# A change to a kernel

A Trainium2 kernel in Tile. Each change is traced through the code before it is run; then its result is given, and at the end why.

## The inputs

From the reference program:

~~~python
D_MODEL = 1024
BATCH = 1
SEQ = 512
DEPTH = 2
HEAD_DIM = 64
ROPE_DIMS = HEAD_DIM // 4
ROPE_THETA = 500000.0
Q_BLOCK = 128
CONV_W = 3
CONV_WIDTH = 512
DIFF_HEADS = 4
DIFF_V_DIM = 2 * HEAD_DIM
NSA_HEADS = 8
NSA_GROUPS = 2
NSA_HPG = NSA_HEADS // NSA_GROUPS
CMP_BLOCK = 32
CMP_STRIDE = 16
SEL_BLOCK = 64
SEL_TOPK = 16
N_LOCAL_SEL = 2
WINDOW = 512
PHI_HIDDEN = 128
BRANCH_WIDTH = 512
N_BRANCHES = 3
D_FF = 2816
ALPHA = (2 * DEPTH) ** 0.25
BETA = (8 * DEPTH) ** -0.25
LN_EPS = 1e-5
NEG = -1e30
BIG = 1e30
COL_SIZES = (CONV_WIDTH, CONV_WIDTH, CONV_WIDTH,
             DIFF_HEADS * 2 * HEAD_DIM, DIFF_HEADS * 2 * HEAD_DIM, DIFF_HEADS * DIFF_V_DIM,
             NSA_HEADS * HEAD_DIM, 6 * NSA_GROUPS * HEAD_DIM, N_BRANCHES * NSA_HEADS,
             N_BRANCHES * D_MODEL)
D_IN = sum(COL_SIZES)
SPLIT_POINTS = tuple(int(c) for c in np.cumsum(COL_SIZES)[:-1])
N_MIXERS = 2
N_A_LAYERS = (DEPTH + 1) // 2
N_B_LAYERS = DEPTH // 2
RMS_EPS = 1e-6
def setup_inputs(seed=0):
    out = dict(first_inputs(seed))
    for name, value in second_inputs(seed + 1).items():
        if name != "x":
            out[name + "_2"] = value
    return out
def setup_inputs(seed=0):
    import zlib
    import numpy as np
    out = dict(_drawn_inputs(seed))
    spreads = {}
    factors = {'diff_lambda': 2.957,
     'diff_subln': 6.569,
     'ffn_conv_b': 3.234,
     'a_gate_b_2': 8.0,
     'b_w1_2': 8.0,
     'b_w2_2': 8.0,
     'b_a0_2': 3.055,
     'b_a1_2': 3.023,
     'b_a2_2': 3.154,
     'b_gn_b_2': 8.0,
     'nsa_cmp_pos': 4.416,
     'a_conv_b_2': 3.256,
     'a_b_out_2': 3.48}
    for name, (base, spread) in spreads.items():
        noise = np.random.default_rng([zlib.crc32(name.encode()), seed]).standard_normal(out[name].shape)
        drawn = base * np.exp(spread * noise) if base else spread * noise
        out[name] = __import__('jax').numpy.asarray(drawn.astype(out[name].dtype))
    for name, factor in factors.items():
        out[name] = (out[name] * factor).astype(out[name].dtype)
    return out
~~~

## The kernel

This version passes the check below. Parts that the changes do not touch are left out, as marked.

~~~python
import math
from contextlib import ExitStack, contextmanager
import numpy as np
import concourse.bass as bass
import concourse.tile as tile
from concourse import mybir
F32 = mybir.dt.float32
F32R = mybir.dt.float32r
I32 = mybir.dt.int32
AF = mybir.ActivationFunctionType
OP = mybir.AluOpType
AX = mybir.AxisListType
S = 512
D = 1024
NT = 4
# ... lines 16 to 23 left out
        self.tiles, self.n = tiles, n
# ... lines 25 to 47 left out
HP = np.concatenate([np.arange(h * 64, h * 64 + 64) for h in (0, 4, 1, 5, 2, 6, 3, 7)])
class Cols:
    def __init__(self):
        self.parts, self.off, self.n = [], {}, 0
    def add(self, name, a):
        self.off[name] = (self.n, a.shape[1])
        self.parts.append(a)
        self.n += a.shape[1]
    def array(self):
        return np.ascontiguousarray(np.concatenate(self.parts, axis=1))
def const_cols():
# ... lines 59 to 61 left out
    c.add("ident", np.eye(128, dtype=np.float32))
    c.add("mask", np.where(k <= q, 0.0, NEG).astype(np.float32))
# ... lines 64 to 66 left out
    c.add("cmask", np.where(valid, 0.0, NEG).astype(np.float32).reshape(128, 128))
    c.add("cvalid", valid.astype(np.float32).reshape(128, 128))
    pos = np.arange(S, dtype=np.float32)
    inv = (np.float32(500000.0) ** (-np.arange(0, 16, 2, dtype=np.float32) / np.float32(16))).astype(np.float32)
    ang = pos[:, None] * inv[None, :]
    cs = np.cos(ang.astype(np.float64)).astype(np.float32)
    sn = np.sin(ang.astype(np.float64)).astype(np.float32)
    for nm, a in (("cos", cs), ("sin", sn)):
        a = np.concatenate([a, a], 1).reshape(NT, 128, 16).transpose(1, 0, 2).reshape(128, 64)
        c.add(nm, a)
    c.add("hsel", (np.arange(128)[:, None] // 64 == np.arange(2)[None, :]).astype(np.float32))
    return c
def rwkv_consts():
    c = Cols()
# ... lines 81 to 87 stand in the diff
    c = Cols()
    for l in range(2):
        for j in range(3):
            c.add(f"ca{l}{j}", col(p["conv_a_w"][l, j]))
            c.add(f"fc{l}{j}", col(p["ffn_conv_w"][l, j]))
        c.add(f"fb{l}", col(p["ffn_conv_b"][l]))
# ... lines 94 to 98 left out
    for nm, src in (("lcb", "a_conv_b"), ("bin", "a_b_in"), ("gb", "a_gate_b"), ("lam", "a_lambda"), ("w0", "b_w0"),
                    ("a0", "b_a0"), ("kk", "b_k_k"), ("ka", "b_k_a"), ("rk", "b_r_k"), ("gng", "b_gn_g"), ("gnb", "b_gn_b")):
        c.add(nm, col(g(src).reshape(-1)))
# ... lines 102 to 104 left out
def layout(p):
    a = {"x": np.ascontiguousarray(p["x"][0])}
    cc, vc = const_cols(), vec_cols(p)
    a["cst"], a["vec"] = cc.array(), vc.array()
# ... lines 109 to 111 left out
    for l in range(2):
        rows.append(np.concatenate([p["diff_lambda"][l].reshape(-1), np.tile(p["diff_subln"][l], 4),
                                    np.zeros(256, np.float32)]))
# ... lines 115 to 119 left out
    a["phi2"] = np.ascontiguousarray(np.concatenate([w2, w2], 3))
# ... lines 121 to 138 left out
    a["cst2"] = rwkv_consts()
# ... lines 140 to 146 left out
    a["wrwa"] = np.ascontiguousarray(np.concatenate([cols(g("b_w1")), cols(g("b_a1"))], 2)).reshape(1, 128, 1024)
    a["wrg1"] = np.ascontiguousarray(cols(g("b_g1"))).reshape(1, 128, 1024)
    tiles = lambda w: w.reshape(-1, 8, 128).transpose(1, 0, 2)
    a["wrl"] = np.ascontiguousarray(np.concatenate([tiles(g("b_w2")), tiles(g("b_a2"))], 1))
# ... lines 151 to 159 left out
    return a, cc.off, vc.off
class Core:
    def __init__(self, ctx, tc, I, out, coff, voff):
        self.tc, self.nc, self.I, self.out = tc, tc.nc, I, out
        nc = tc.nc
        P = lambda n: ctx.enter_context(tc.tile_pool(name=n, bufs=1))
        self.gb = self.sb = P("gb")
        self.nb, self.rp, self.cfg, self.nph = None, None, {}, 0
        self.wp = P("wp")
        self.ps = ctx.enter_context(tc.tile_pool(name="ps", bufs=1, space=bass.MemoryType.PSUM))
        self.dr = ctx.enter_context(tc.tile_pool(name="dr", bufs=1, space=bass.MemoryType.DRAM))
        self.coff, self.voff, self.led, self.kvd, self.open = coff, voff, {}, {}, []
        nco = sum(n for _, n in coff.values())
        nve = sum(n for _, n in voff.values())
        self.cst = self.gb.tile([128, nco], F32, name="cst")
        self.vec = self.sb.tile([128, nve], F32, name="vec")
        nc.sync.dma_start(self.cst, I["cst"])
        nc.gpsimd.dma_start(self.vec, I["vec"])
        self.ident = self.c("ident")
        self.ident_r = self.sb.tile([128, 128], F32R, name="ident_r")
        self.mask_r = self.sb.tile([128, 128], F32R, name="mask_r")
        nc.scalar.activation(self.ident_r, self.ident, AF.Copy)
        nc.scalar.activation(self.mask_r, self.c("mask"), AF.Copy)
        self.hsel = self.c("hsel")
    def c(self, n):
        o, w = self.coff[n]
        return self.cst[:, o:o + w]
    def v(self, n, j=None):
        o, w = self.voff[n]
        return self.vec[:, o:o + w] if j is None else self.vec[:, o + j:o + j + 1]
    def t(self, shape, tag, bufs, dt=F32, name=None):
        return self.sb.tile(shape, dt, tag=tag, bufs=self.cfg.get(tag, bufs), name=name or tag)
    def g(self, shape, tag, bufs, dt=F32, name=None):
        return self.gb.tile(shape, dt, tag=tag, bufs=bufs, name=name or tag)
    @contextmanager
    def phase(self, which="sb", **cfg):
        old = getattr(self, which), self.cfg
        self.nph += 1
        with self.tc.tile_pool(name=f"{which}{self.nph}", bufs=1, reuse_waits="tile") as p:
# ... lines 199 to 208 left out
    def banks(self, n):
        return [self.bank("mm") for _ in range(min(n, 3))] + [self.bank("av") for _ in range(n - 3)]
    def bank(self, tag):
        return self.ps.tile([128, 512], F32, tag=tag, bufs={"mm": 3, "av": 1, "sc": 2, "tr": 2}[tag], name=tag)
    def row(self, i, w=1024, o=0, tag=None):
        if tag:
            t = self.t([128, w], tag, 1, name="row")
        elif self.nb is not None:
            t = self.nb.tile([128, w], F32, tag="row", bufs=3, name="row")
# ... lines 218 to 221 left out
    def row_dma(self, t, i, w, o):
        src = self.I["rows"]
        self.late(self.nc.sync.dma_start(t, bass.AP(tensor=src.tensor, offset=src.offset + i * 1024 + o,
                                                    ap=[[0, 128], [1, w]])))
    def W(self, name, u):
        nc = self.nc
        w = self.I[name].shape[2]
        st = self.wp.tile([128, w], F32, tag="wst", bufs=2, name="wst")
        nc.sync.dma_start(st, self.I[name][u])
        hi = self.wp.tile([128, w], F32R, tag="whi", bufs=4, name="whi")
        lo = self.wp.tile([128, w], F32R, tag="wlo", bufs=3, name="wlo")
        nc.scalar.activation(hi, st, AF.Copy)
        nc.gpsimd.tensor_sub(lo, st, hi.bitcast(F32))
        return hi, lo
    def W_in(self, name, u, his, los):
        nc = self.nc
        st = self.wp.tile([128, 1024], F32, tag="wst", bufs=2, name="wst")
        nc.sync.dma_start(st, self.I[name][u])
        w = 1024 // len(his)
        for i, (hi, lo) in enumerate(zip(his, los)):
            s = slice(i * w, i * w + w)
            nc.scalar.activation(hi, st[:, s], AF.Copy)
# ... lines 244 to 250 left out
    def tokens(self, xT, units, evac, bank="mm"):
        mm = self.nc.tensor.matmul
        pss = self.banks(NT)
        for t in range(NT):
            ts = slice(t * 128, t * 128 + 128)
            for k, (hi, lo) in enumerate(units):
# ... lines 257 to 262 left out
        mm = self.nc.tensor.matmul
        mm(out, lh, rh, start=start, stop=False)
        mm(out, lh, rl, start=False, stop=False)
        return mm(out, ll, rh, start=False, stop=stop)
    def split(self, hi, lo, src, scale=1.0):
        nc = self.nc
        nc.scalar.activation(hi, src, AF.Copy, scale=scale)
        if scale == 1.0:
            nc.vector.tensor_sub(lo, src, hi.bitcast(F32))
        else:
            nc.vector.scalar_tensor_tensor(lo, src, scale, hi.bitcast(F32), op0=OP.mult, op1=OP.subtract)
    def lead(self, name, us, xT):
        w = [self.W(name, u) for u in us]
        pss = [self.bank("mm") for _ in us]
# ... lines 277 to 282 left out
        for u, ps in zip(us, pss):
            self.led[name, u] = ps
    def tmm(self, name, u, xT, n=512):
# ... lines 286 to 288 left out
        ps = self.bank("mm")
        nk = hi.shape[1] // 128
        for k in range(nk):
            s = slice(k * 128, k * 128 + 128)
            self.mm3(ps[:, :n], hi[:, s], lo[:, s], xT[k][0], xT[k][1], k == 0, k == nk - 1)
        return ps
    def nmm(self, name, u0, xT, evac, cb=512, nk=8, tail=1, toks=NT, t0=0, tag="mm", side=()):
        pss = self.banks(toks) if tag == "mm" else [self.bank(tag) for _ in range(toks)]
        nu = nk // 2
        units = []
        for kp in range(nu):
            units.append(self.W(name, u0 + kp))
# ... lines 301 to 308 left out
            for t, k2 in todo:
                hi, lo = units[k2]
                ts = slice(t * 128, t * 128 + 128)
                for kk in range(2):
# ... lines 313 to 319 left out
                    mm(o, xl, hi[:, s], start=False, stop=k == nk - 1)
                if k2 == nu - 1:
                    evac(t0 + t, pss[t][:, :cb])
    def rsqrt(self, v, n, iters=3):
# ... lines 324 to 330 left out
        for _ in range(iters):
# ... lines 332 to 335 left out
    def rs1(self, v, n=1.0):
# ... lines 337 to 343 left out
        for _ in range(3):
# ... lines 345 to 347 left out
    def to_T(self, src, xT, t):
        nc = self.nc
        ts = slice(t * 128, t * 128 + 128)
        for b in range(2):
            ps = self.bank("tr")
            for k in range(4):
                kk = (4 * b + k) * 128
                nc.tensor.transpose(ps[:, k * 128:k * 128 + 128], src[:, kk:kk + 128], self.ident)
            p3 = ps.rearrange("p (k t) -> p k t", k=4)
            self.split(xT[0][:, 4 * b:4 * b + 4, ts], xT[1][:, 4 * b:4 * b + 4, ts], p3)
    def big(self, shape, dt=F32R, name="big"):
        return self.g(shape, "big", 4, dt, name)
    def rows(self, name, n=1):
        return Rows([self.g([128, 1024], "x4", 4, name=name) for _ in range(4)], n)
# ... lines 362 to 371 left out
    def skew(self, gen=None):
        if gen is not None:
            self.open.append(gen)
# ... lines 375 to 378 left out
    def ln_fin(self, x, t, st, g, b, xT):
# ... lines 380 to 386 left out
        hs = [x[:, t, i * 512:i * 512 + 512] for i in range(2)]
        for i in range(1 if t == NT - 1 else 2):
            nc.scalar.activation(hs[i], hs[i], AF.Identity, bias=nm)
            nc.gpsimd.tensor_mul(hs[i], hs[i], g[:, i * 512:i * 512 + 512])
        rs = self.rs1(ve)
        yield
        if t == NT - 1:
            nc.vector.scalar_tensor_tensor(hs[1], hs[1], nm, g[:, 512:1024], op0=OP.add, op1=OP.mult)
        for i in range(2):
            nc.vector.scalar_tensor_tensor(hs[i], hs[i], rs, b[:, i * 512:i * 512 + 512], op0=OP.mult, op1=OP.add)
# ... lines 397 to 399 left out
    def rope(self, z, t, heads):
# ... lines 401 to 403 left out
        if len(shp) == 3:
            cb = cs.unsqueeze(1).to_broadcast(shp)
            sb = sn.unsqueeze(1).to_broadcast(shp)
        else:
            cb = cs.unsqueeze(1).unsqueeze(1).to_broadcast(shp)
            sb = sn.unsqueeze(1).unsqueeze(1).to_broadcast(shp)
# ... lines 410 to 416 left out
    def mixer(self, l, xT, x, xsrc):
# ... lines 418 to 421 left out
        for cb in range(2):
            def ev(t, ps, cb=cb):
                nc.scalar.activation(zkv[:, t, cb * 396:cb * 396 + 396], ps, AF.Copy)
            self.nmm(f"wkv{l}", cb * 4, xT, ev, cb=396)
        mT = self.mem_tiles(l)
        def evq(t, ps):
            nc.scalar.activation(zq[:, t, :], ps, AF.Copy)
        self.nmm(f"wq{l}", 0, xT, evq)
        gate = self.t([128, 24, NT], "gate", 1)
        kTh = [self.t([128, S], "k", 8, F32R, "kTh") for _ in range(2)]
        kTl = [self.t([128, S], "k", 8, F32R, "kTl") for _ in range(2)]
        V = [self.t([128, NT, 128], "k", 8, name="V") for _ in range(2)]
        for t in range(NT):
# ... lines 435 to 437 left out
            nc.scalar.activation(gt, zkv[:, t, 768:792], AF.Tanh, scale=0.5)
            nc.vector.tensor_scalar(gate[:, :, t], gt, 0.5, 0.5, op0=OP.mult, op1=OP.add)
        for kind in range(2):
# ... lines 441 to 443 left out
            for t in range(NT):
                o = (2 + 2 * kind) * 128
                nc.tensor.transpose(ps[:, t * 128:t * 128 + 128], zkv[:, t, o:o + 128], self.ident)
# ... lines 447 to 454 left out
        wphi = [[self.t([128, 512], "q", 8, name="wphi") for _ in range(4)] for _ in range(2)]
# ... lines 456 to 458 left out
        for a in range(2):
# ... lines 460 to 462 left out
            for t in range(NT):
                nc.tensor.transpose(ps[:, t * 128:t * 128 + 128], zkv[:, t, a * 128:a * 128 + 128], self.ident)
            for g in range(2):
                r = slice(64 * g, 64 * g + 64)
                nc.scalar.activation(KK[0:64, g, 0:512], ps[r], AF.Copy)
# ... lines 468 to 589 left out
        for w_, lst, tag, scale in ((0, dq, "q", 0.125), (1, dk, "k", 1.0)):
# ... lines 591 to 602 left out
        lr = self.row(8 + l, 256, tag="lr")
# ... lines 604 to 633 left out
        for h in range(4):
# ... lines 635 to 648 left out
            rr = self.rsqrt(ss, NT)
# ... lines 650 to 745 left out
    def ffn(self, l, x, xT, pre=None):
        nc = self.nc
        groups = [range(0, 8), range(8, 16), range(16, 22)]
        hs = {}
# ... lines 750 to 771 left out
        def down(gi):
            js = list(groups[gi])
            fin = gi == 2
            for cb in range(2):
                nu = len(js) // 2
                u0 = cb * 11 + js[0] // 2
# ... lines 778 to 787 left out
                if fin and cb == 1:
                    self.tokens([hs[j] for j in js], kept, evac)
                    continue
# ... lines 791 to 793 left out
                self.nmm(f"wn{l}", u0, [hs[j] for j in js], evac, nk=len(js),
# ... lines 795 to 820 left out
    def square(self, src, ss, i):
        j = self.nb.tile([128, 512], F32, tag="junk", bufs=1, name="junk")
        self.nc.scalar.activation(j[:, :src.shape[1]], src, AF.Square, accum_out=ss[:, i:i + 1])
# ... lines 824 to 827 left out
    def pre_norm(self, x, t, g, work, sink):
        nc = self.nc
        ss = self.nb.tile([128, 2], F32, tag="ss2", bufs=10, name="ss")
# ... lines 831 to 837 left out
        dg = self.nb.tile([128, 128], F32, tag="dg", bufs=2, name="dg")
        nc.vector.tensor_scalar(dg, self.ident, rs, None, op0=OP.mult)
        ts = slice(t * 128, t * 128 + 128)
        for b in range(2):
# ... lines 842 to 845 left out
            p3 = ps.rearrange("p (k t) -> p k t", k=4)
            if len(sink) == 2:
                self.split(sink[0][:, 4 * b:4 * b + 4, ts], sink[1][:, 4 * b:4 * b + 4, ts], p3)
            else:
                nc.scalar.activation(sink[0][:, 4 * b:4 * b + 4, ts], p3, AF.Copy)
# ... lines 851 to 856 left out
    def workset(self):
        return [[self.nb.tile([128, 512], F32, tag="work", bufs=8, name="work") for _ in range(2)] for _ in range(NT)]
    def out_proj(self, name, yT, x, post_g, pre_g, sink, bias=None, tiles=None):
# ... lines 860 to 864 left out
        ss = [self.nb.tile([128, 2], F32, tag="ss2", bufs=10, name="ss") for _ in range(NT)]
# ... lines 866 to 888 left out
    def mem_tiles(self, i):
        nc = self.nc
        mT = [[self.t([128, 2, 256], "pt", 9, F32R, "memT") for _ in range(2)] for _ in range(4)]
        if i == 0:
            tmp = lambda n: self.t([128, 512], "tmp", 5, name=n)
            g = [tmp("row") for _ in range(2)]
            for b in range(2):
                self.row_dma(g[b], ROW_MEM, 512, b * 512)
            for t in range(2):
# ... lines 898 to 900 left out
                for b in range(2):
                    w.append(tmp("mem"))
# ... lines 903 to 905 left out
                for b in range(2):
                    nc.vector.scalar_tensor_tensor(w[b], w[b], rs, g[b], op0=OP.mult, op1=OP.mult)
                    ps = self.bank("tr")
                    for k in range(4):
                        nc.tensor.transpose(ps[:, k * 128:k * 128 + 128], w[b][:, k * 128:k * 128 + 128], self.ident)
                    p3 = ps.rearrange("p (k t) -> p k t", k=4)
                    for k2 in range(2):
                        m = mT[2 * b + k2]
                        ts = slice(t * 128, t * 128 + 128)
                        self.split(m[0][:, :, ts], m[1][:, :, ts], p3[:, 2 * k2:2 * k2 + 2, :])
# ... lines 916 to 923 left out
    def mem_proj(self, i, mk):
# ... lines 925 to 929 left out
        for m in range(8):
            if m % 2 == 0:
                st = tmp("kst")
            ps = self.tmm(f"wck{i}", m, mk, 256)
            nc.scalar.activation(st[:, m % 2 * 256:m % 2 * 256 + 256], ps[:, 0:256], AF.Copy)
            if m % 2:
                nc.sync.dma_start(kd[:, m - 1:m + 1, :], st.rearrange("p (m t) -> p m t", m=2))
        for cb in range(2):
            def ev(t, ps, cb=cb):
                st = tmp("vst")
                nc.scalar.activation(st, ps, AF.Copy)
                nc.sync.dma_start(vd[t][:, cb * 512:cb * 512 + 512], st)
            self.nmm(f"wcv{i}", 4 * cb, mk, ev, toks=2)
# ... lines 943 to 950 left out
    def mem_split(self, kv, i):
        a, h = kv[i // 2], i % 2
        hi, lo = (a[:, j, 4 * h:4 * h + 4] if i < 2 else a[:, j, h] for j in range(2))
        self.late(self.nc.scalar.activation(hi, lo.bitcast(F32), AF.Copy))
        self.late(self.nc.gpsimd.tensor_sub(lo, lo.bitcast(F32), hi.bitcast(F32)))
    def cross(self, i, x, xT, kv, post_g, pre_g):
# ... lines 957 to 960 left out
        for m in range(8):
            ps = self.tmm(f"wcq{i}", m, xT)
            qs.append(self.pair("qqqqkkkk"[m]))
# ... lines 964 to 967 left out
        for h in range(4):
# ... lines 969 to 985 left out
            for kc in range(2):
                ps = self.bank("tr")
                for t in range(NT):
                    nc.tensor.transpose(ps[:, t * 128:t * 128 + 128], P[:, t, kc * 128:kc * 128 + 128], self.ident)
                PT.append(self.pair("pt"))
                self.split(PT[kc][0], PT[kc][1], ps)
            for c in range(2):
# ... lines 993 to 997 left out
                o.append(self.pair("qqqqkkkk"[m]))
# ... lines 999 to 1001 left out
        def tiles(i):
            if i % 2 == 0:
                hold.append(self.big([128, 2, 2, 1024], name="wres"))
# ... lines 1005 to 1008 left out
    def mlp(self, i, x, xT, post_g, pre_g, sink):
# ... lines 1010 to 1012 left out
        hs = {}
        def up(j):
# ... lines 1015 to 1018 left out
            hs[j] = self.pair("qk"[j % 2])
            self.split(hs[j][0], hs[j][1], r)
        work = self.workset()
        ss = [self.nb.tile([128, 2], F32, tag="ss2", bufs=10, name="ss") for _ in range(NT)]
        gp = self.row(post_g)
        gn = self.row(pre_g) if pre_g is not None else None
        if sink == []:
            sink.append(self.big([128, KC, S], F32, "hn"))
        def down(gi):
# ... lines 1028 to 1030 left out
            for cb in range(2):
                def evac(t, ps, cb=cb):
                    if gi == 0:
                        nc.scalar.activation(work[t][cb], ps, AF.Copy)
# ... lines 1035 to 1041 left out
                if fin and cb == 1:
                    self.tokens([hs[j] for j in js], kept, evac)
                    continue
# ... lines 1045 to 1047 left out
                self.nmm(f"wmd{i}", cb * 16 + js[0] // 2, [hs[j] for j in js], evac, nk=len(js),
# ... lines 1049 to 1059 left out
        for gi, g in enumerate(groups):
# ... lines 1061 to 1064 left out
    def rglru(self, x, xT):
# ... lines 1066 to 1073 left out
        nc.scalar.activation(s, s, AF.Exp, scale=-1.0)
# ... lines 1075 to 1096 left out
        def conv_in(h):
            conv, cs = [], []
            for c in range(2):
# ... lines 1100 to 1104 left out
                nc.scalar.activation(cv, u, AF.Identity, scale=self.v("lc3", m), bias=self.v("lcb", m))
# ... lines 1106 to 1108 left out
                conv.append(cv)
                cs.append(self.pair("k"))
# ... lines 1111 to 1113 left out
        last = None
        for h in range(4):
# ... lines 1116 to 1120 left out
            for g in range(2):
                hi, lo = self.W("wlg", 4 * g + h)
                for c in range(2):
# ... lines 1124 to 1129 left out
                    act.append(nc.scalar.activation(gt, ps, AF.Tanh, scale=0.5, bias=hb[:, 8 * g + m:8 * g + m + 1]))
                    gts[g, c] = gt
            if last is not None:
                for a in act:
                    self.in_turn(a, last)
            aa, sqs = [], []
            for c in range(2):
# ... lines 1137 to 1139 left out
                act.append(nc.scalar.activation(a, gts[0, c], AF.Exp, scale=m4[:, m:m + 1], bias=m4[:, m:m + 1]))
                act.append(nc.scalar.activation(sq, gts[0, c], AF.Tanh, scale=p2[:, m:m + 1], bias=p2[:, m:m + 1]))
                aa.append(a)
                sqs.append(sq)
            for c in range(2):
                last = nc.scalar.activation(sqs[c], sqs[c], AF.Sqrt)
                for a in act:
                    self.in_turn(last, a)
                act = [last]
            for c in range(2):
# ... lines 1150 to 1159 left out
                self.in_turn(ins, last)
                last = ins
                nc.vector.tensor_mul(hh, hh, y)
                self.split(yT[0][:, m, :], yT[1][:, m, :], hh, 0.5)
        T2 = self.newT()
        self.out_proj("wlo", self.pairs(yT), x, ROW_G + 1, ROW_G + 2, T2, bias=ROW_BOUT,
                      tiles=[lambda g=g: self.halves(g) for g in (["k"] * 4, ["k"] * 4, ["pt"] * 4, ["q"] * 4)])
# ... lines 1167 to 1177 stand in the diff
            nc.vector.tensor_scalar(K[nm], self.v(src), a, b, op0=OP.mult, op1=OP.add)
        om = self.t([128, 48], "om", 1)
        o = self.voff["mu0"][0]
        nc.vector.tensor_scalar(om, self.vec[:, o:o + 48], -1.0, 1.0, op0=OP.mult, op1=OP.add)
        four = lambda name, dt=F32: self.g([128, 1024], "x4", 4, dt, name)
# ... lines 1183 to 1196 stand in the diff
            nc.vector.scalar_tensor_tensor(m[:, 1:], hn[:, k, :S - 1], self.v(f"mu{j}", k), m[:, 1:],
                                           op0=OP.mult, op1=OP.add)
            return m
        def mixT(j, out, ks, a, o):
            for i, k in enumerate(ks):
                m = mix(j, k)
                out.append((a[:, o + 2 * i, :], a[:, o + 2 * i + 1, :]))
                self.split(*out[-1], m)
        def raw(name):
# ... lines 1206 to 1216 stand in the diff
        ss = self.bank("sc")
        self.lead_k("wrk", range(3), mk)
        w = raw("wrwa")
        hid = self.bank("av")
        for m in range(8):
            ps = self.tmm("wrk", m, mk)
            evac(m, 0, ps)
            sq = self.t([128, 512], "ksq", 2)
            nc.scalar.activation(sq, ps, AF.Square, scale=self.v("kk", m))
            for h in range(2):
                nc.tensor.matmul(ss[64 * h:64 * h + 64, 0:256], sel(m), sq[:, h * 256:h * 256 + 256],
# ... lines 1228 to 1236 left out
        nc.scalar.activation(f[64:128], hid[64:128], AF.Copy)
        self.split(K["wa"][0], K["wa"][1], f)
        mixT(0, mr, range(4, 8), b[0], 0)
        sv = self.t([128, 256], "eb", 4, name="sv")
        nc.vector.tensor_scalar(sv, ss[:, 0:256], 1e-30, None, op0=OP.max)
        self.rsqrt_w(iv, sv)
        nc.vector.tensor_scalar(iv, iv, 1e12, None, op0=OP.min)
# ... lines 1244 to 1246 left out
        for h in range(2):
            nc.sync.dma_start(ivd[h], iv[64 * h:64 * h + 16])
        st = {}
        late = []
        def prep(cs, h, end=False, after=None):
            for c in cs:
# ... lines 1253 to 1255 left out
                late.append(st[c, h])
# ... lines 1257 to 1264 left out
        ps = self.bank("mm")
# ... lines 1266 to 1268 left out
        nc.scalar.activation(f, ps, AF.Tanh, scale=0.5)
# ... lines 1270 to 1277 left out
        def vproj(cb, t0, toks, tag="mm"):
            def ev(t, ps):
                v = self.t([128, 512], "ea", 4, name="v")
                nc.scalar.activation(v, ps, AF.Copy)
# ... lines 1282 to 1284 left out
        oT = [[None] * 8 for _ in range(2)]
# ... lines 1286 to 1299 left out
        K["UV"] = q(b2, 4, 4).rearrange("p (n c s) -> p n c s", n=2, c=8)
# ... lines 1301 to 1316 left out
    def lead_k(self, name, us, xT):
        w = [self.W(name, u) for u in us]
        pss = [self.bank("mm") for _ in us]
# ... lines 1320 to 1323 left out
        for u, ps in zip(us, pss):
            self.led[name, u] = ps
    def rsqrt_w(self, y, v):
        nc = self.nc
        b = self.t([128, 256], "eb", 4, name="rb")
        nc.vector.tensor_scalar(y.bitcast(I32), v.bitcast(I32), -0.5, MAGIC, op0=OP.mult, op1=OP.add)
        for _ in range(3):
            nc.vector.tensor_mul(b, y, v)
            nc.vector.scalar_tensor_tensor(b, b, -0.5, y, op0=OP.mult, op1=OP.mult)
            nc.vector.scalar_tensor_tensor(y, b, 1.5, y, op0=OP.add, op1=OP.mult)
    def W2(self, name, u):
        nc = self.nc
        st, hi, lo = (self.t([128, 128], n, b, dt) for dt, n, b in ((F32, "w2s", 2), (F32R, "w2h", 3), (F32R, "w2l", 3)))
        nc.sync.dma_start(st, self.I[name][u])
# ... lines 1338 to 1343 stand in the diff
        cc = lambda nm: K[nm][:, c:c + 1]
        ch = lambda ap: ap.rearrange("p (n s) -> p n s", n=4)
        ts = slice(h * 256, h * 256 + 256)
        hi, lo = self.W2("wrl", c)
        bk, gg = K["ws"][2 * h + c // 4]
        bk, gg = bk[:, c % 4 * 512:c % 4 * 512 + 512], gg[:, c % 4 * 1024:c % 4 * 1024 + 1024]
        BK = bk.rearrange("p (n a s) -> p n a s", n=4, a=2)
        BN = bk.rearrange("p (n s) -> p n s", n=4)
# ... lines 1352 to 1358 stand in the diff
        pw, pa = ps[:, 0:256], self.bank("tr")[:, 0:256]
        self.mm3(pw, hi[r0], lo[r0], wa[0][r0], wa[1][r0], True, True)
        self.mm3(pa, hi[r1], lo[r1], wa[0][r1], wa[1][r1], True, True)
        nc.scalar.activation(tw, pw, AF.Tanh, scale=0.5, bias=cc("w0h"))
        nc.scalar.activation(ta, pa, AF.Tanh, scale=0.5, bias=cc("a0h"))
        ins = nc.vector.tensor_scalar(tw, tw, 1.0, None, op0=OP.add)
        if after is not None:
            self.in_turn(ins, after)
        nc.vector.tensor_tensor_scan(L, K["scan"], tw, 0.0, op0=OP.mult, op1=OP.add)
        nc.gpsimd.tensor_sub(tw, L, tw)
        nc.scalar.activation(tw, tw, AF.Exp, scale=-KAP)
        nc.scalar.activation(Pm, L, AF.Exp, scale=-KAP)
        nc.scalar.activation(L, L, AF.Exp, scale=KAP)
        PC = self.t([128, 4], "PC", 12)
        nc.vector.tensor_copy(PC, ch(Pm)[:, :, 63])
# ... lines 1374 to 1392 stand in the diff
        nc, K = self.nc, self.rk
        mm = nc.tensor.matmul
        BK, G, kr = s["BK"], s["G"], s["kr"]
        flat = lambda ap: ap.rearrange("p a b -> p (a b)")
        for g in range(2):
# ... lines 1398 to 1407 stand in the diff
        bon = s["bon"] = self.t([128, 2, 2], "bon", 12)
        nc.scalar.activation(bon, tp[:, 0:4].rearrange("p (t h) -> p t h", t=2), AF.Copy)
        for n in range(4):
            nc.tensor.transpose(tp[:, n * 128:n * 128 + 128], flat(BK[:, n]), self.ident)
        nc.scalar.activation(s["bk"], tp, AF.Copy)
    def rwkv_inverse1(self, u, e):
        nc, K = self.nc, self.rk
        md = self.dr.tile([32, 64, 64], F32, name=f"md{u}")
        ad = self.dr.tile([32, 32, 32], F32, name=f"ad{u}")
        eng = nc.sync
# ... lines 1418 to 1424 stand in the diff
        tmp = K["tmp"]
        half, rows = (lambda b: slice(q0 + 32 * b, q0 + 32 * b + 32)), (lambda b: slice(32 * b, 32 * b + 32))
        for b in range(2):
            eng.dma_start(M[half(b)], md[:, rows(b), rows(b)])
        nc.gpsimd.memset(K["A"][q1], 0.0)
        nc.gpsimd.memset(K["A"][q1, 0::33], 1.0)
        for s in range(31):
            n, m = 31 - s, s + 1
            t3 = tmp[q1, 0:n * m].rearrange("p (a b) -> p a b", a=n)
            e.tensor_tensor(t3, M[q1, s, s + 1:].unsqueeze(2).to_broadcast([64, n, m]),
                            A[q1, s, 0:m].unsqueeze(1).to_broadcast([64, n, m]), op=OP.mult)
            ins = e.tensor_tensor(A[q1, s + 1:, 0:m], A[q1, s + 1:, 0:m], t3, op=OP.add)
        eng.dma_start(ad, A[half(0)])
        nc.scalar.activation(M[q1], A[q1].rearrange("p t s -> p s t"), AF.Copy)
        for b in (1, 0):
            eng.dma_start(md[:, rows(b), rows(b)], M[half(b)])
        a = K["A11", u % 2] = self.t([128, 16, 32], "ksq", 2, name="A11")
        for u0, m, o in us:
# ... lines 1443 to 1449 stand in the diff
        nc, K = self.nc, self.rk
        mm = nc.tensor.matmul
        ps = self.bank("av")
        Z = self.t([128, 512], "ea", 4, name="Z").rearrange("p (u s) -> p u s", u=16)
        p4 = ps.rearrange("p (u s) -> p u s", u=16)
        G = K["ws"][u][1].rearrange("q (u x c) -> q u x c", u=16, x=2)
# ... lines 1456 to 1469 stand in the diff
        banks, last_mm = [self.bank("mm") for _ in range(2)], {}
        hs2 = [slice(64 * g, 64 * g + 64) for g in range(2)]
        V = K["v"][h * 256:h * 256 + 256, c0 * 128:c0 * 128 + 512]
        def mm(i, *a, **kw):
            ins = nc.tensor.matmul(*a, **kw, skip_group_check=True)
            if i // 2 in last_mm:
                self.in_turn(ins, last_mm[i // 2])
            last_mm[i // 2] = ins
        for n in range(4):
            p = n % 2
            ns = slice(n * 64, n * 64 + 64)
            vr, ur = slice(64 * p, 64 * p + 64), slice(64 * (1 - p), 64 * (1 - p) + 64)
# ... lines 1482 to 1520 stand in the diff
        for s in sts:
            s["Y"], s["vb"] = s["BN"][:, 0:2, :], s["BN"][:, 2:4, :]
            v4 = s["vb"].rearrange("p t (h d) -> p t h d", h=2)
            nc.gpsimd.tensor_tensor(v4, v4, s["bon"].unsqueeze(3).to_broadcast([128, 2, 2, 64]), op=OP.mult)
    def rwkv_post(self, q0, h, sts):
        nc, K = self.nc, self.rk
        b4 = lambda ap: ap.unsqueeze(2).to_broadcast([128, 4, 64])
        f = lambda nm: self.t([128, 256], "eb", 4, name=nm)
        ts = slice(h * 256, h * 256 + 256)
        mean, var = self.t([128, 16], "sm16", 4), self.t([128, 16], "sm16", 4)
        y4 = [s["Y"].rearrange("p t (h d) -> p (t h) d", h=2) for s in sts]
        for i, y in enumerate(y4):
            nc.vector.tensor_reduce(mean[:, 4 * i:4 * i + 4], y, axis=AX.X, op=OP.add)
        nc.vector.tensor_scalar(mean, mean, 1.0 / 64, None, op0=OP.mult)
        for i, y in enumerate(y4):
# ... lines 1536 to 1542 left out
        for i, s in enumerate(sts):
# ... lines 1544 to 1547 left out
            for t in range(2):
                nc.tensor.transpose(ps[:, t * 128:t * 128 + 128], s["Y"][:, t, :], self.ident)
                nc.tensor.transpose(ps[:, 256 + t * 128:256 + t * 128 + 128], vb[:, t, :], self.ident)
# ... lines 1551 to 1554 left out
            nc.scalar.activation(o, ps[:, 0:256], AF.Identity, scale=self.v("gng", c), bias=self.v("gnb", c))
            nc.vector.tensor_add(o, o, ps[:, 256:512])
            nc.vector.tensor_mul(o, o, pg)
            oT = self.rp.tile([128, 2, 256], F32R, tag="rk", bufs=16, name="oT")
            nc.scalar.activation(oT[:, 0, :], o, AF.Copy)
            nc.gpsimd.tensor_sub(oT[:, 1, :], o, oT[:, 0, :].bitcast(F32))
            out.append((oT[:, 0, :], oT[:, 1, :]))
        return out
P_OFF = [0, 128, 384, 768]
def build(tc, I, out, coff, voff, stop=None, start=None):
    with ExitStack() as ctx:
# ... lines 1566 to 1626 left out
        with k.phase("rp"):
# ... lines 1628 to 1651 left out
~~~

## The check

Each version is built for the chip and then run in the instruction-level simulator with its race detector on. The run must end, and the outputs must be finite and agree with the reference within bounds. A version can fail by a data race, a semaphore race, a deadlock, NaN or inf, wrong values, a read of memory that it has not written, or a refusal by the build. The simulator fills memory that was never written with NaN and refuses most reads of bytes that still belong to an earlier tile. Tile gives a tile its slot at its first write; tiles of one tag take their slots in the order in which the code first writes them, while other ready work may be reordered; a deadlock over slots is found when the kernel is built. The race detector takes semaphore waits and drains, with what follows from them, as order. Queue order serves between TensorE's matmuls and transposes, except in the row-tile case below; on another engine it does not order a compute instruction's write after an earlier compute instruction's read, whatever the distance. It also counts as data races, when nothing orders them, two engines on one PSUM bank and 32-partition quadrant, reads included; two matmuls from different row tiles of one tiling mode into one bank and quadrant; and two Pool instructions in which different Q7 cores both read or both write the same 16 partitions, the cores being counted from each operand's start partition. A wait on an engine's compute instruction covers its earlier compute instructions. Most reads of SBUF or PSUM bytes last written under another tensor's name are refused, padding included.

## Change 1, to the kernel above

~~~diff
--- before.py
+++ after.py
@@ -81,7 +81,7 @@
     c.add("scan", np.tile((np.arange(256) % 64 != 0).astype(np.float32)[None, :], (128, 1)))
     s = np.arange(128)[:, None] % 64
     t = np.arange(64)[None, :]
-    c.add("g", np.concatenate([(s < t), (s <= t)], 1).astype(np.float32))
+    c.add("g", np.concatenate([(s <= t), (s < t), (s < t), (s <= t)], 1).astype(np.float32))
     c.add("sel", (np.arange(80)[None, :] == 14 + np.arange(128)[:, None] // 64).astype(np.float32))
     return c.array()
 def vec_cols(p):
@@ -1167,11 +1167,11 @@
         return self.pairs(T2)
     def rwkv(self, x, hn, xsrc):
         nc = self.nc
-        cst = self.t([128, 464], "cst2", 1)
+        cst = self.t([128, 592], "cst2", 1)
         nc.gpsimd.dma_start(cst, self.I["cst2"])
         K = self.rk = {}
-        K["scan"], K["gmask"] = cst[:, 0:256], cst[:, 256:384]
-        sel = lambda m: cst[:, 398 - 2 * m:462 - 2 * m]
+        K["scan"], K["gmask"] = cst[:, 0:256], cst[:, 256:512]
+        sel = lambda m: cst[:, 526 - 2 * m:590 - 2 * m]
         for nm, src, a, b in (("w0h", "w0", 0.5, 0.0), ("a0h", "a0", 0.5, 0.0), ("nkk", "kk", -1.0, 0.0),
                               ("ka1", "ka", 0.5, 0.0), ("ka2", "ka", -0.5, 1.0)):
             K[nm] = self.t([128, 8], "lru", 5)
@@ -1183,14 +1183,15 @@
         K["M"], K["A"] = four("M"), four("A")
         K["wa"], K["g"] = ([a[:, 0:512], a[:, 512:1024]] for a in (four("wa", F32R), four("hg", F32R)))
         K["tmp"] = self.t([128, 256], "itmp", 1)
-        iv = K["iv"] = self.t([128, 256], "iv", 1)
+        iv = self.t([128, 256], "eb", 4, name="iv")
         b = [self.big([128, KC, S], F32R, f"mx{i}") for i in range(3)]
         b3 = hn.rearrange("p k s -> p (k s)")
         q = lambda a, i, n: a[:, i * 512:(i + n) * 512]
         E = [self.t([128, 2048], "wse", 2) for _ in range(2)]
         K["SB"] = [[self.t([128, 128], "SB", 16) for _ in range(2)] for _ in range(8)]
-        for a, _ in K["SB"]:
-            nc.gpsimd.memset(a, 0.0)
+        for ab in K["SB"]:
+            for a in ab:
+                nc.gpsimd.memset(a, 0.0)
         def mix(j, k):
             m = self.t([128, 512], "ea", 4, name="mix")
             nc.scalar.activation(m, hn[:, k, :], AF.Copy, scale=om[:, 8 * j + k:8 * j + k + 1])
@@ -1206,11 +1207,13 @@
             w = self.wp.tile([128, 1024], F32, tag="wst", bufs=2, name="wraw")
             nc.sync.dma_start(w, self.I[name][0])
             return w
-        K["kr"] = [[self.rp.tile([128, 2, 256], F32, tag="rk", bufs=16, name="kr") for _ in range(8)]
+        K["kr"] = [[self.rp.tile([128, 512], F32, tag="rk", bufs=16, name="kr") for _ in range(8)]
                    for _ in range(2)]
         def evac(m, i, ps):
             for h in range(2):
-                nc.scalar.activation(K["kr"][h][m][:, i, :], ps[:, h * 256:h * 256 + 256], AF.Copy)
+                to = self.kr_views(K["kr"][h][m])[i]
+                src = ps[:, h * 256:h * 256 + 256]
+                nc.scalar.activation(to, self.like(src, i), AF.Copy)
         mk, mr, mv = [], [], []
         mixT(2, mk, range(4), b[0], 0)
         mixT(2, mk, range(4, 8), b[1], 0)
@@ -1338,6 +1341,13 @@
         nc.scalar.activation(hi, st, AF.Copy)
         nc.gpsimd.tensor_sub(lo, st, hi.bitcast(F32))
         return hi, lo
+    def kr_views(self, a):
+        return (a.rearrange("p (a w) -> p a w", a=2)[:, :, 64:192],
+                a.rearrange("p (a b s) -> p a b s", a=2, b=4)[:, :, 0::3, :])
+    def like(self, ap, i):
+        if i == 0:
+            return ap.rearrange("p (a w) -> p a w", a=2)
+        return ap.rearrange("p (a b s) -> p a b s", a=2, b=2)
     def rwkv_prep(self, c, h, after):
         nc, K = self.nc, self.rk
         mm = nc.tensor.matmul
@@ -1352,7 +1362,8 @@
         G = gg.rearrange("p (u n s) -> p u n s", u=2, n=4)
         tw, L, Pm, ta = (gg[:, i * 256:i * 256 + 256] for i in range(4))
         kr = K["kr"][h][c]
-        k, r = kr[:, 0, :], kr[:, 1, :]
+        k, r = self.kr_views(kr)
+        lk, lr = (lambda ap: self.like(ap, 0)), (lambda ap: self.like(ap, 1))
         r0, r1 = slice(0, 64), slice(64, 128)
         wa = [w[:, ts] for w in K["wa"]]
         ps = self.bank("sc")
@@ -1374,19 +1385,20 @@
         nk = self.t([128, 256], "eb", 4, name="nk")
         for g in range(2):
             nc.sync.dma_start(nk[64 * g:64 * g + 64], K["ivd"][h, 2 * c + g:2 * c + g + 1].to_broadcast([64, 256]))
-        nc.vector.scalar_tensor_tensor(nk, k, cc("nkk"), nk, op0=OP.mult, op1=OP.mult)
+        nc.vector.scalar_tensor_tensor(lk(nk), k, cc("nkk"), lk(nk), op0=OP.mult, op1=OP.mult)
         bks = [BK[:, p::2, 1 - p, :] for p in range(2)]
         for p in range(2):
             nc.vector.scalar_tensor_tensor(bks[p], ch(ta)[:, p::2], 1.0, ch(nk)[:, p::2], op0=OP.add, op1=OP.mult)
         for p in range(2):
             nc.vector.scalar_tensor_tensor(bks[p], bks[p], -0.5, ch(L)[:, p::2], op0=OP.mult, op1=OP.mult)
         nc.vector.tensor_scalar(ta, ta, cc("ka1"), cc("ka2"), op0=OP.mult, op1=OP.add)
-        nc.vector.tensor_mul(ta, ta, k)
-        nc.vector.tensor_mul(k, nk, tw)
+        nc.vector.tensor_mul(lk(ta), lk(ta), k)
+        nc.vector.tensor_mul(k, lk(nk), lk(tw))
         for p in range(2):
             nc.vector.tensor_mul(BK[:, p::2, p, :], ch(ta)[:, p::2], ch(L)[:, p::2])
-        nc.vector.scalar_tensor_tensor(nk, r, self.v("rk", c), ta, op0=OP.mult, op1=OP.mult)
-        nc.gpsimd.tensor_mul(r, r, Pm)
+        for a in range(2):
+            nc.vector.scalar_tensor_tensor(lr(nk)[:, a], r[:, a], self.v("rk", c), lr(ta)[:, a], op0=OP.mult, op1=OP.mult)
+        nc.gpsimd.tensor_mul(r, r, lr(Pm))
         return dict(c=c, kr=kr, BK=BK, bk=bk, BN=BN, G=G, PC=PC, rka=nk,
                     M=gg.rearrange("q (u x c) -> q u x c", u=4, x=2))
     def rwkv_chunks(self, s):
@@ -1398,10 +1410,10 @@
             rr = slice(64 * g, 64 * g + 64)
             ps = self.bank("sc" if g else "tr")
             for n in range(4):
-                mm(ps[:, n * 128:n * 128 + 128], flat(BK[rr, n]), kr[rr, :, n * 64:n * 64 + 64],
+                mm(ps[:, n * 128:n * 128 + 128], flat(BK[rr, n]), kr[rr, n * 128:n * 128 + 128],
                    start=True, stop=True)
-            p3, mk = ps.rearrange("p (n s) -> p n s", n=4), K["gmask"].unsqueeze(1).to_broadcast([128, 4, 128])
-            nc.vector.tensor_mul(G[:, g], p3, mk)
+            p3, mk = ps.rearrange("p (n s) -> p n s", n=2), K["gmask"].unsqueeze(1).to_broadcast([128, 2, 256])
+            nc.vector.tensor_mul(G[:, g].rearrange("p (n m) s -> p n (m s)", m=2), p3, mk)
         tp = self.bank("tr")
         for t in range(2):
             mm(tp[:, 2 * t:2 * t + 2], s["rka"][:, t * 128:t * 128 + 128], self.hsel, start=True, stop=True)
@@ -1418,7 +1430,7 @@
         G = K["ws"][u][1].rearrange("q (u x c) -> q u x c", u=16, x=2)
         us = [(64 * (1 - p), G[:, :, p], slice(16 * p, 16 * p + 16)) for p in range(2)]
         for u0, m, o in us:
-            eng.dma_start(md[o].rearrange("u s t -> s u t"), m[u0:u0 + 64, :, 0:64])
+            eng.dma_start(md[o].rearrange("u s t -> s u t"), m[u0:u0 + 64, :, u0:u0 + 64])
         q0 = u % 2 * 64
         q1 = slice(q0, q0 + 64)
         M, A = (K[nm].rearrange("p (s t) -> p s t", s=32) for nm in "MA")
@@ -1443,7 +1455,7 @@
             eng.dma_start(a[u0:u0 + 32], ad[o].rearrange("u s t -> s u t"))
         for b in (1, 0):
             for u0, m, o in us:
-                eng.dma_start(m[u0 + 32 * b:u0 + 32 * b + 32, :, 32 * b:32 * b + 32],
+                eng.dma_start(m[u0 + 32 * b:u0 + 32 * b + 32, :, u0 + 32 * b:u0 + 32 * b + 32],
                               md[o, rows(b), rows(b)].rearrange("u s t -> s u t"))
         return ins
     def rwkv_inverse2(self, u, sts):
@@ -1456,14 +1468,14 @@
         hf = [(slice(64 * (1 - p), 64 * (1 - p) + 32), slice(64 * (1 - p) + 32, 64 * (1 - p) + 64)) for p in range(2)]
         for i in range(16):
             for p, (lo_, hi_) in enumerate(hf):
-                mm(p4[hi_, i], G[lo_, i, p, 32:64], K["A11", u % 2][lo_, i], start=True, stop=True)
+                mm(p4[hi_, i], G[lo_, i, p, hi_], K["A11", u % 2][lo_, i], start=True, stop=True)
         for lo_, hi_ in hf:
             nc.scalar.activation(Z[hi_], p4[hi_], AF.Copy)
         for i in range(16):
             for p, (lo_, hi_) in enumerate(hf):
-                mm(p4[lo_, i], Z[hi_, i], G[hi_, i, p, 32:64], start=True, stop=True)
+                mm(p4[lo_, i], Z[hi_, i], G[hi_, i, p, hi_], start=True, stop=True)
         for p, (lo_, hi_) in enumerate(hf):
-            nc.vector.tensor_copy(G[lo_, :, p, 32:64], p4[lo_])
+            nc.vector.tensor_copy(G[lo_, :, p, hi_], p4[lo_])
     def rwkv_steps(self, u, sts):
         nc, K = self.nc, self.rk
         h, c0 = u // 2, u % 2 * 4
@@ -1482,39 +1494,37 @@
             first, last = h == 0 and n == 0, h == 1 and n == 3
             UV = K["UV"][:, p, c0:c0 + 4]
             nc.sync.dma_start(UV[vr], V[ns].rearrange("s (c d) -> s c d", c=4))
-            S0 = [K["SB"][c0 + i][1 - p] for i in range(4)]
-            Yp, Rp = ([banks[i // 2][:, (2 * (i % 2) + j) * 128:(2 * (i % 2) + j) * 128 + 128] for i in range(4)]
-                      for j in range(2))
+            S0, S2 = ([K["SB"][c0 + i][a] for i in range(4)] for a in (1 - p, p))
+            A, B = ([banks[i // 2][:, (2 * (i % 2) + j) * 128:(2 * (i % 2) + j) * 128 + 128] for i in range(4)]
+                    for j in range(2))
             R = []
             for i, s in enumerate(sts):
                 if not first:
-                    mm(i, Rp[i][ur], s["kr"][:, 0, ns], S0[i], start=True, stop=False)
+                    mm(i, A[i], s["kr"][:, n * 128:n * 128 + 128], S0[i], start=True, stop=False)
                 for g, hs in enumerate(hs2):
-                    mm(i, Rp[i][ur, hs], s["G"][vr, g, n, 0:64], UV[vr, i, hs], start=first, stop=True)
-                R.append(self.t([128, 128], "R", 7))
-                nc.scalar.activation(R[i][ur], Rp[i][ur], AF.Copy)
+                    mm(i, A[i][:, hs], s["G"][vr, g, n, :], UV[vr, i, hs], start=first, stop=True)
+                R.append(self.t([128, 128], "R", 8))
+                nc.scalar.activation(R[i], A[i], AF.Copy)
+            if not first and not last:
+                for i, s in enumerate(sts):
+                    nc.scalar.activation(S2[i], S0[i], AF.Copy, scale=s["PC"][:, n:n + 1])
             for i, s in enumerate(sts):
                 for g, hs in enumerate(hs2):
-                    mm(i, Rp[i][ur, hs], s["G"][ur, g, n, 0:64], R[i][ur, hs], start=True, stop=True)
-                nc.scalar.activation(UV[ur, i], Rp[i][ur], AF.Copy)
+                    mm(i, B[i][ur, hs], s["G"][ur, g, n, ur], R[i][ur, hs], start=True, stop=True)
+                nc.scalar.activation(UV[ur, i], B[i][ur], AF.Copy)
             for i, s in enumerate(sts if not last else ()):
-                S2 = K["SB"][c0 + i][p]
-                if first:
-                    mm(i, Rp[i], s["BN"][:, n], UV[:, i], start=True, stop=True)
-                    for hs in hs2:
-                        nc.scalar.activation(S2[hs, hs], Rp[i][hs, hs], AF.Copy, scale=s["PC"][hs, n:n + 1])
-                    continue
-                mm(i, Rp[i], self.ident, S0[i], start=True, stop=False)
                 for hs in hs2:
-                    mm(i, Rp[i][hs, hs], s["BN"][:, n, hs], UV[:, i, hs], start=False, stop=True)
-                nc.scalar.activation(S2, Rp[i], AF.Copy, scale=s["PC"][:, n:n + 1])
+                    mm(i, B[i][hs, 0:64], s["BN"][:, n, hs], UV[:, i, hs], start=True, stop=True)
+                for hs in hs2:
+                    if first:
+                        nc.scalar.activation(S2[i][hs, hs], B[i][hs, 0:64], AF.Copy, scale=s["PC"][hs, n:n + 1])
+                    else:
+                        nc.vector.scalar_tensor_tensor(S2[i][hs, hs], B[i][hs, 0:64], s["PC"][hs, n:n + 1],
+                                                       S2[i][hs, hs], op0=OP.mult, op1=OP.add)
             for i, s in enumerate(sts):
-                if not first:
-                    mm(i, Yp[i][vr], s["kr"][:, 1, ns], S0[i], start=True, stop=False)
                 for g, hs in enumerate(hs2):
-                    mm(i, Yp[i][vr, hs], s["G"][:, g, n, 64:128], UV[:, i, hs], start=first, stop=True)
-                if p:
-                    nc.vector.tensor_copy(s["BN"][:, n // 2, :], Yp[i])
+                    mm(i, A[i][vr, hs], s["G"][ur, g, n, vr], UV[ur, i, hs], start=True, stop=True)
+                nc.vector.tensor_add(s["BN"][vr, n // 2, :], A[i][vr], R[i][vr])
         bk = K["ws"][u][0].rearrange("p (c n s) -> p c n s", c=4, n=4)
         for t in range(2):
             nc.sync.dma_start(bk[:, :, 2 + t], V[t * 128:t * 128 + 128].rearrange("s (c d) -> s c d", c=4))
~~~

### Trace

1. Hunks in order.
 - `c.add("g", ...)`: mask 128 to 256 columns.
 - `cst2` tile 464 to 592 columns; `gmask` slice and `sel` offsets move.
 - `iv`: tag `iv` to tag `eb`; all 16 `SB` tiles are memset.
 - `kr` becomes [128,512]; `evac`, `kr_views` and `like` re-lay it.
 - `rwkv_prep`: operands become 3-D and 4-D views.
 - `rwkv_chunks`: `rhs` and mask shapes.
 - `rwkv_inverse1/2`: the columns of `G` that hold the matrix.
 - `rwkv_steps`: PSUM quarters `A`, `B`; `R` whole with 8 slots; `S2` formed in two parts; `BN` written every `n`.

2. Constants. 256 (scan) + 256 (g) + 80 (sel) = 592, the tile's width. `sel` starts at 512, and 512+14 = 526, so `526 - 2*m` matches the old 384+14 = 398. At m=0 the slice is 526:590, at m=7 it is 512:576; both lie inside.

3. Space. `cst2` grows 128 x 4 = 512 B, `R` grows one [128,128] fp32 slot = 512 B, and `iv` gives back 1024 B. The net is zero. `kr` stays 2048 B in tag `rk`, the size of `oT`.

4. Can `iv` in `eb` jam four slots? First writes run `sv`, then `y` (`iv`) at the first line of `rsqrt_w`, then `rb`: three live. `sv` and `rb` end with `rsqrt_w`, and `iv` ends with the two printed DMAs to `ivd`. Nothing printed needs a fifth slot before that. `K["iv"]` has no printed reader; the lines between the min and the DMAs are left out.

5. Layout of `kr`. `k` is columns 64:192 of each 256. Even chunk (offset 0:128) holds k at 64:128, odd chunk (128:256) holds k at its 0:64. `r` takes blocks 0 and 3: even chunk 0:64, odd chunk 64:128. So even is [r|k] and odd is [k|r]. `like(src,0)` gives [128,2,128], `like(src,1)` gives [128,2,2,64]; shapes and token order agree with the views. With p=0, `vr`=0:64 and `ur`=64:128; with p=1 they swap. Hence k columns equal `ur` and r columns equal `vr` for both parities.

6. `rwkv_prep`. `lk(nk)`, `k` and `lk(tw)` are all [128,2,128]. The `rka` line runs per `a` with [128,2,64] operands. It reads `r` before `nc.gpsimd.tensor_mul(r, r, lr(Pm))`, and `nk` has been consumed by `tensor_mul(k, ...)` before being overwritten, as intended. Could VectorE's write of `k` meet Pool's write of `r`? The columns are disjoint (64:192 against 0:64 and 192:256 in each 256). Every operand starts at partition 0, so each Q7 core keeps to its 16 partitions.

7. `rwkv_chunks`. `rhs` `kr[rr, n*128:n*128+128]` puts chunk columns in the order of step 5. The mask is (<=,<) for even and (<,<=) for odd, so r gets <= and k gets <. `p3` is [128,2,256]; `G[:, g]` [128,4,128] regroups to [128,2,256] with n=0,1 in the first 256. They agree.

8. Inverse. `u0 = 64*(1-p)` is 64 for p=0 and 0 for p=1. Rows at `u0` are the b rows, since `bks[p]` uses `a = 1-p`. Columns `u0:u0+64` are now k. The write-back to `u0+32*b` and the `hi_` columns (`u0+32:u0+64`) replace 32b and 32:64 exactly. Did a column slice get left at the old base? All five uses were moved.

9. Steps, first trip, h=0 n=0. There is no `kr` matmul; `mm(i, A[i][:, hs], s["G"][vr, g, n, :], UV[vr, i, hs], start=first...)` writes all 128 partitions and both 64-column halves. `R[i]` therefore copies no unwritten PSUM. `B[ur]` comes from the inverse and `R[ur]`, then goes to `UV[ur]`. The state goes to `B[hs,0:64]`, then only the diagonal blocks of `SB[..][0]`; its off-diagonal blocks hold the memset's zeros. `A[vr]` is overwritten with the b contribution, and `A[vr] + R[vr]` gives Y.

10. Middle trip, h=0 n=1, p=1. S0 = `SB[0]`, S2 = `SB[1]`. `A` is `kr`^T S0 with start=True, then `G[vr]` V with start=False. Were the bits cleared in between? Only the same tile's `kr` matmul starts in that bank first, and chunk i=1's start comes after chunk i=0 has finished accumulating. `S2 = S0*PC` covers the whole tile, then `B*PC + S2` fixes the diagonals: PC*(S0 + increment), the old formula. The later start=True matmuls overwrite values already copied to `R`.

11. Across h: n=3 of h=0 leaves the state in `SB[1]`; n=0 of h=1 reads S0 = `SB[1]`. The last trip, h=1 n=3, skips both the ACT copy and the update loop, so no half-built state is read.

12. `BN` is written at each n now. n=0 writes `BN[0:64,0]` after the state matmul has read `BN[:,0]`; n=1 writes `BN[64:128,0]`; n=2 and n=3 write block 1, last read as `lhsT` at n=1. Blocks 2 and 3 are intact until the `V` DMA after the loop. These are reads by TensorE and a write by VectorE on one tile, which Tile's access history orders.

13. Row tiles in a bank: `A` uses K=64 at `vr`, `B` uses K=64 at `ur`, and queue order does not serve across row tiles of one tiling mode. Does something wait? Bank 0 holds i=0,1. ACT copies `R[0]` and `R[1]` from bank 0 after the `A` matmuls; same-bank pairs of two engines within a tensor are serialized, so `B`'s matmul waits for ACT, which waited for `A`. Likewise ACT's `UV` copy stands between `B` and the state matmuls, the ACT or VectorE state read between those and the final `A[vr]`, and `tensor_add` before the next n, where the row tile flips. Each boundary holds a wait.

14. PSUM sharing by ACT and VectorE: for one bank, a matmul lies between every ACT read and VectorE read, and Tile serializes pairs anyway. The PSUM page of the Trainium skill counts reader against reader as a collision per bank and quadrant; the chain keeps them apart.

15. Legality. `scalar_tensor_tensor` takes one PSUM input (`B`), one SBUF (`S2`) and the scalar `PC[hs]`, all starting at the same partition. `tensor_add` takes `A[vr]` and `R[vr]`, one of them PSUM. K=64, M=128 matmuls at row 64 already appear in `rwkv_chunks`. The VectorE limit of a single PSUM tensor input, stated by the Trainium skill's PSUM page, is met.

16. Slots of `R`: 4 per n, 8 slots; n+2 reuses those of n after its `tensor_add`. Each `SB` tile has its own slot among 16, first written by its memset.

17. ACT rewrites S2 at n, a buffer ACT read as S0 at n-1. Between them lie VectorE's update of the other buffer, TensorE's read of that, and the ACT `R` copy waiting on TensorE, so the read is covered.

18. Weighing: no fault followed to a failure. The riskiest new access is the split of Y between `R[vr]` and the restarted `A[vr]`; the whole-tile copy `nc.scalar.activation(R[i], A[i], AF.Copy)` before the restart closes it. The residue is the left-out lines. The forecast is a pass.

Verdict before the run: it passes the check (chance of passing: 86 in 100).

### Result

The version passed the check. It also gave the right result on a Trainium2 chip.

## Why change 1 passed

A near version failed with a data race:

~~~text
PsumBankConflict: PSUM bank conflict (core 0): PE WRITE(mm_23416) and the earlier PE WRITE(mm_23416) both use PSUM bank 4, partitions 0-31, and nothing orders them: the earlier instruction is PE instruction #13392 and engine PE is only synchronized with PE instructions through #13388. PSUM collision: two Tensor Engine matmuls from different row tiles (stationary operands at SBUF partitions 0 and 64, tiling mode 64x128) write the same PSUM bank quadrant (partitions 0-127 and 0-127) without ordering. The PE array runs different row tiles of one tiling mode concurrently; on trn2 this is NRT error 1004 (PSUM_COLLISION) at 4 or more fp32 columns per matmul and silently wrong sums at 1-2 columns.
[cut]
~~~

From that version to this one:

~~~diff
--- before.py
+++ after.py
@@ -1184,10 +1184,13 @@
         K["wa"], K["g"] = ([a[:, 0:512], a[:, 512:1024]] for a in (four("wa", F32R), four("hg", F32R)))
         K["tmp"] = self.t([128, 256], "itmp", 1)
-        iv = K["iv"] = self.t([128, 256], "iv", 1)
+        iv = self.t([128, 256], "eb", 4, name="iv")
         b = [self.big([128, KC, S], F32R, f"mx{i}") for i in range(3)]
         b3 = hn.rearrange("p k s -> p (k s)")
         q = lambda a, i, n: a[:, i * 512:(i + n) * 512]
         E = [self.t([128, 2048], "wse", 2) for _ in range(2)]
-        K["SB"] = [[self.t([128, 64], "SB", 16) for _ in range(2)] for _ in range(8)]
+        K["SB"] = [[self.t([128, 128], "SB", 16) for _ in range(2)] for _ in range(8)]
+        for ab in K["SB"]:
+            for a in ab:
+                nc.gpsimd.memset(a, 0.0)
         def mix(j, k):
             m = self.t([128, 512], "ea", 4, name="mix")
@@ -1497,10 +1500,10 @@
             R = []
             for i, s in enumerate(sts):
-                for hs in hs2 if not first else ():
-                    mm(i, A[i][:, hs], s["kr"][hs, n * 128:n * 128 + 128], S0[i][hs], start=True, stop=False)
+                if not first:
+                    mm(i, A[i], s["kr"][:, n * 128:n * 128 + 128], S0[i], start=True, stop=False)
                 for g, hs in enumerate(hs2):
                     mm(i, A[i][:, hs], s["G"][vr, g, n, :], UV[vr, i, hs], start=first, stop=True)
-                R.append(self.t([128, 128], "R", 7))
-                nc.scalar.activation(R[i][ur], A[i][ur], AF.Copy)
+                R.append(self.t([128, 128], "R", 8))
+                nc.scalar.activation(R[i], A[i], AF.Copy)
             if not first and not last:
                 for i, s in enumerate(sts):
@@ -1513,13 +1516,14 @@
                 for hs in hs2:
                     mm(i, B[i][hs, 0:64], s["BN"][:, n, hs], UV[:, i, hs], start=True, stop=True)
-                if first:
-                    nc.scalar.activation(S2[i], B[i][:, 0:64], AF.Copy, scale=s["PC"][:, n:n + 1])
-                else:
-                    nc.vector.scalar_tensor_tensor(S2[i], B[i][:, 0:64], s["PC"][:, n:n + 1], S2[i],
-                                                   op0=OP.mult, op1=OP.add)
+                for hs in hs2:
+                    if first:
+                        nc.scalar.activation(S2[i][hs, hs], B[i][hs, 0:64], AF.Copy, scale=s["PC"][hs, n:n + 1])
+                    else:
+                        nc.vector.scalar_tensor_tensor(S2[i][hs, hs], B[i][hs, 0:64], s["PC"][hs, n:n + 1],
+                                                       S2[i][hs, hs], op0=OP.mult, op1=OP.add)
             for i, s in enumerate(sts):
                 for g, hs in enumerate(hs2):
-                    mm(i, A[i][vr, hs], s["G"][ur, g, n, vr], UV[ur, i, hs], start=False, stop=True)
-                nc.vector.tensor_copy(s["BN"][vr, n // 2, :], A[i][vr])
+                    mm(i, A[i][vr, hs], s["G"][ur, g, n, vr], UV[ur, i, hs], start=True, stop=True)
+                nc.vector.tensor_add(s["BN"][vr, n // 2, :], A[i][vr], R[i][vr])
         bk = K["ws"][u][0].rearrange("p (c n s) -> p c n s", c=4, n=4)
         for t in range(2):
~~~

The easiest place to break was the state product into `A[i]`. The near version issued it per half: `s["kr"][hs, n * 128:n * 128 + 128]` against `S0[i][hs]`. Each matmul had K=64, at stationary partitions 0 and then 64, with 128 outputs. They went back to back into one bank with only queue order between them. The message states the deciding rule: different row tiles of one tiling mode, here 64x128, on one bank quadrant need an order. The two halves are the likely pair. For p=0, the second half followed by `s["G"][vr, g, n, :]` at partition 0 is such a pair too.

This version issues one K=128 matmul, `mm(i, A[i], s["kr"][:, n * 128:n * 128 + 128], S0[i], start=True, stop=False)`. That needs a block-diagonal `SB` of [128,128]: the memsets supply the zeros, the scaled copy of `S0[i]` into `S2[i]` carries them along, and the increments write only `S2[i][hs, hs]`. The remaining K=64 change from `vr` (`A`) to `ur` (`B`) has the ACT copy into `R[i]` between.

The near version also ended with `start=False` on `A[i][vr, hs]`. By the PSUM page, the state matmuls' `start=True` on `B`, on every trip but the last, had cleared that bank's bits, so the partial sum would be overwritten. Here `start=True` with `tensor_add(... A[i][vr], R[i][vr])` avoids that.

The trace in hindsight. Step 13 raised the deciding question and found the ACT copy between `vr` and `ur`. It left out the `kr` matmul, whose K=128 form is what removes the near version's race; steps 9 and 10 cover the block-diagonal zeros and the restart.

Two false claims stand in step 13. "before the next n, where the row tile flips": the final `A` matmuls use `ur`, which equals the next `vr`, so the row tile does not flip between them and the next `G[vr]` matmuls. "Each boundary holds a wait": `kr` (K=128) and `G[vr]` (K=64) follow each other with none; they are not two row tiles of one mode.

Step 4 rested partly on left-out lines about `iv`; the pass settles that doubt for the build and simulator. The chip run gave the right result too.

To carry over. When a block-diagonal product is issued as K=64 matmuls at partitions 0 and 64 into one PSUM bank and quadrant, look for a wait between them, or for a single K=128 matmul over zero-filled off-diagonal blocks. Check also whether another `start=True` in that bank falls before a later `start=False`.
